# A change to a kernel

A Trainium2 kernel in raw Bass. Each change is traced through the code before it is run; then its result is given, and at the end why.

## The inputs

From the reference program:

~~~python
D_MODEL = 1024
BATCH = 1
SEQ = 1024
DEPTH = 1
POOL_WINDOWS = (2, 4, 8, 16)
POOL_GROUPS = len(POOL_WINDOWS)
POOL_WIDTH = D_MODEL // 2
POOL_GROUP_DIM = POOL_WIDTH // POOL_GROUPS
HEAD_DIM = 64
ATTN_WIDTH = D_MODEL // 2
N_HEADS = ATTN_WIDTH // HEAD_DIM
Q_BLOCK = 128
N_BRANCHES = 2
D_FF = ((8 * D_MODEL + 3 * 256 - 1) // (3 * 256)) * 256
RMS_EPS = 1e-6
IN_SPLITS = (POOL_WIDTH, ATTN_WIDTH, ATTN_WIDTH, ATTN_WIDTH, N_HEADS, D_MODEL, D_MODEL)
IN_WIDTH = sum(IN_SPLITS)
kernel_name = "hybrid_pool_fox_gated_block"
_drawn_inputs = setup_inputs
def setup_inputs(seed: int = 0) -> dict:
    key = jax.random.key(seed)
    ks = jax.random.split(key, 16)
    f32 = jnp.float32
    n = lambda k, shape, fan_in: jax.random.normal(k, shape, f32) * (fan_in ** -0.5)
    return {
        "x": jax.random.normal(ks[0], (BATCH, SEQ, D_MODEL), f32),
        "norm1_g": 1.0 + 0.02 * jax.random.normal(ks[1], (DEPTH, D_MODEL), f32),
        "w_in": n(ks[2], (DEPTH, D_MODEL, IN_WIDTH), D_MODEL),
        "b_forget": 2.0 + 0.5 * jax.random.normal(ks[3], (DEPTH, N_HEADS), f32),
        "pool_mix": n(ks[4], (DEPTH, POOL_GROUPS, POOL_GROUP_DIM, POOL_GROUP_DIM), POOL_GROUP_DIM),
        "pool_scale": 1.0 + 0.1 * jax.random.normal(ks[5], (DEPTH, POOL_WIDTH), f32),
        "w_pool_out": n(ks[6], (DEPTH, POOL_WIDTH, D_MODEL), POOL_WIDTH),
        "w_attn_out": n(ks[7], (DEPTH, ATTN_WIDTH, D_MODEL), ATTN_WIDTH),
        "w_out": n(ks[8], (DEPTH, D_MODEL, D_MODEL), D_MODEL),
        "norm2_g": 1.0 + 0.02 * jax.random.normal(ks[9], (DEPTH, D_MODEL), f32),
        "w_ffn_gate": n(ks[10], (DEPTH, D_MODEL, D_FF), D_MODEL),
        "w_ffn_up": n(ks[11], (DEPTH, D_MODEL, D_FF), D_MODEL),
        "w_ffn_down": n(ks[12], (DEPTH, D_FF, D_MODEL), D_FF),
        "norm_f_g": 1.0 + 0.02 * jax.random.normal(ks[13], (D_MODEL,), f32),
    }
def setup_inputs(seed=0):
    import zlib
    import numpy as np
    out = dict(_drawn_inputs(seed))
    spreads = {}
    factors = {'norm1_g': 4.346, 'norm2_g': 4.239, 'norm_f_g': 2.742}
    for name, (base, spread) in spreads.items():
        noise = np.random.default_rng([zlib.crc32(name.encode()), seed]).standard_normal(out[name].shape)
        drawn = base * np.exp(spread * noise) if base else spread * noise
        out[name] = __import__('jax').numpy.asarray(drawn.astype(out[name].dtype))
    for name, factor in factors.items():
        out[name] = (out[name] * factor).astype(out[name].dtype)
    return out
~~~

## The kernel

This version passes the check below. Parts that the changes do not touch are left out, as marked.

~~~python
import concourse.bass as bass
from concourse import mybir
from contextlib import ExitStack
P = 128
S = 1024
D = 1024
NT = S // P
KD = D // P
HALF = 512
BW = 512
NH = 8
DH = 64
NG = 4
DFF = 2816
KF = DFF // P
# ... lines 16 to 22 left out
VH = VF // 2
C_U3 = 14
C_GATE = C_U3 + 1
C_OUT = C_GATE + 3 * KD
C_FFN = C_OUT + 2 * KD
C_DOWN = C_FFN + 2 * KF
C_END = C_DOWN + 2 * KF
# ... lines 30 to 41 left out
def wait(eng, sem, value):
    if not isinstance(value, int) or value > 0:
        eng.wait_ge(sem, value)
def qk_units(p, n):
    return n + 1 if isinstance(p, int) and p == 0 else 6 * p - 1 + n
def fill_units(p, n, last):
    return 4 + 6 * 3 + n - 4 if last else 6 * p + 4 + n
def hybrid_block(nc, x, norm1_g, w_in, b_forget, pool_mix, pool_scale, w_pool_out, w_attn_out,
# ... lines 50 to 69 left out
    ctx = ExitStack()
    with ctx:
        base = -(-nc.sbuf_base // 32) * 32
        slab_words = (nc.sbuf_usable_end - base) // 4 // 8 * 8 - 16
        ctx.enter_context(nc.sbuf_tensor("slab", [P, slab_words], f32))
        end = base + slab_words * 4
        at = [base]
        def place(name, shape, dt=f32):
            n = 4
            for d in shape[1:]:
                n *= d
            t = nc.alloc_sbuf_tensor_at(name, shape, dt, offset=at[0])
            at[0] += -(-n // 32) * 32
            assert at[0] <= end, (name, at[0] - end)
            return t
# ... lines 85 to 94 stand in the diff
        u_st = place("u_st", [P, S])
        at[0] = gain_at
        gain = place("gain", [P, D])
        ident = place("ident", [P, P])
        ident_r = place("ident_r", [P, P], f32r)
        mask_f = place("mask_f", [P, P])
        mask_r = place("mask_r", [P, P], f32r)
        tri = place("tri", [P, P])
        ones = place("ones", [P, P])
        neg_half = place("neg_half", [P, 1])
        ssq = place("ssq", [P, 24])
        var = place("var", [P, 24])
        rstd = place("rstd", [P, 24])
        negmax = [place(f"negmax{i}", [P, 1]) for i in range(2)]
        rowsum = [place(f"rowsum{i}", [P, 1]) for i in range(2)]
# ... lines 110 to 112 left out
        phase = at[0]
        v_raw = place("v_raw", [P, NT, BW])
        after_v = at[0]
# ... lines 116 to 130 left out
        at[0] = after_v
# ... lines 132 to 145 left out
        at[0] = phase
# ... lines 147 to 150 left out
        after_branches = at[0]
# ... lines 152 to 157 left out
        pool_lo = [place(f"pool_lo{i}", [P, S], f32r) for i in range(2)]
        mix_raw = place("mix_raw", [P, NG, P])
        mix_hi = place("mix_hi", [P, NG, P], f32r)
        mix_lo = place("mix_lo", [P, NG, P], f32r)
        sig_p = place("sig_p", [P, S])
        sig_a = place("sig_a", [P, S])
        at_sig = at[0] - 2 * 4 * S
        at[0] = after_branches
        merged = place("merged", [P, KD, S])
        after_merged = at[0]
        at[0] = phase
        x2 = place("x2", [P, NT, D])
        xn2 = place("xn2", [P, NT, D])
        assert at[0] <= after_branches
        at[0] = after_merged
# ... lines 173 to 179 stand in the diff
        sig_g = [place(f"sig_g{i}", [P, HALF]) for i in range(2)]
        silu = [place(f"silu{i}", [P, HALF]) for i in range(2)]
        at[0] = after_prod
        lg_hi = [place(f"lg_hi{i}", [P, HALF], f32r) for i in range(2)]
        lg_lo = [place(f"lg_lo{i}", [P, HALF], f32r) for i in range(2)]
# ... lines 185 to 190 stand in the diff
            return ctx.enter_context(nc.semaphore(name))
        s_wraw = [sem(f"s_wraw{i}") for i in range(2)]
        s_whi, s_wlo = sem("s_whi"), sem("s_wlo")
        s_gain = sem("s_gain")
        s_const = sem("s_const")
        s_cid = sem("s_cid")
        s_x = [sem(f"s_x{i}") for i in range(2)]
        s_wv = [sem(f"s_wv{i}") for i in range(4)]
        s_wvhi, s_wvlo = sem("s_wvhi"), sem("s_wvlo")
        s_fb = sem("s_fb")
        s_sq, s_var, s_rstd = sem("s_sq"), sem("s_var"), sem("s_rstd")
        s_xn = sem("s_xn")
        s_tp = sem("s_tp")
        s_hshi, s_hthi = sem("s_hshi"), sem("s_hthi")
        s_hslo, s_htlo = sem("s_hslo"), sem("s_htlo")
# ... lines 206 to 230 left out
        s_sgp, s_sga, s_mul, s_mrg = sem("s_sgp"), sem("s_sga"), sem("s_mul"), sem("s_mrg")
        s_lhi, s_llo = sem("s_lhi"), sem("s_llo")
        s_kused, s_tile = sem("s_kused"), sem("s_tile")
        s_add = sem("s_add")
        s_xr = [sem(f"s_xr{i}") for i in range(2)]
        s_x2st = sem("s_x2st")
        s_xn2, s_tp2, s_h2hi, s_h2lo = sem("s_xn2"), sem("s_tp2"), sem("s_h2hi"), sem("s_h2lo")
# ... lines 238 to 243 left out
        def _(sp):
# ... lines 245 to 356 left out
            for n in range(2 * KD):
                rows_chunk(C_OUT + n, 0, wout_d, n % KD)
# ... lines 359 to 365 left out
                if 3 <= n < 3 + NT:
                    sp.dma_start(x2[:, n - 3, :], x_d[n - 3]).then_inc(s_xr[(n - 3) // 4], 16)
            load_cols(C_FFN, 0, wgate_d, 0)
            load_cols(C_FFN + 1, 0, wup_d, 0)
            for t in range(NT):
                wait(sp, s_add, 2 * (t + 1))
                sp.dma_start(x2_d[t], x2[:, t, :]).then_inc(s_x2st, 16)
            with sp.Fori(1, KF) as m:
                load_cols(C_FFN, 2 * m, wgate_d, m * P)
                load_cols(C_FFN + 1, 2 * m, wup_d, m * P)
            wait(sp, s_xn2, NT)
            sp.dma_start(gain[:], norm_f_g.partition_broadcast(P)).then_inc(s_gain, 16)
            def down_chunks(j0, j1, hh):
                with sp.Fori(j0, j1) as j:
                    for u in range(2):
                        rows_chunk(C_DOWN + KF * hh + u, 2 * j, wdown_d, 2 * j + u)
            down_chunks(0, KF // 2 - 3, 0)
            wait(sp, s_x2st, 16 * NT)
            wait(sp, s_prod, 2 * KF)
            for tt in range(4):
                sp.dma_start(y[:, tt, :], x2_d[tt]).then_inc(s_yld, 16)
            down_chunks(KF // 2 - 3, KF // 2, 0)
            down_chunks(0, KF // 2, 1)
            wait(sp, s_out[0], 16 * 4)
            wait(sp, s_out[1], 16 * 4)
        @block.gpsimd
# ... lines 392 to 399 stand in the diff
            def inv_root(n, col):
                wait(pool, s_var, n + 1)
                g.tensor_tensor(rstd[:, bass.ds(col, 1)], var[:, bass.ds(col, 1)], neg_half[:],
                                ALU.pow).then_inc(s_rstd, 1)
            g.memset(neg_half[:], -0.5).then_inc(s_cid, 1)
            g.memset(ident[:], 0.0).then_inc(s_cid, 1)
            pool.wait_ge(s_cid, 2)
            g.affine_select(out=ident[:], in_=ident[:], compare_op=ALU.not_equal, fill=1.0, base=0,
                            pattern=[[-1, P]], channel_multiplier=1).then_inc(s_const, 1)
            inv_root(0, 0)
            inv_root(1, 1)
            g.memset(mask_f[:], 0.0).then_inc(s_cid, 1)
            g.memset(tri[:], 1.0).then_inc(s_cid, 1)
            g.memset(ones[:], 1.0).then_inc(s_const, 1)
            g.memset(f_one[:], 1.0).then_inc(s_const, 1)
# ... lines 415 to 424 left out
            w_low(0)
            w_low(1)
            def stack_low(p, e):
# ... lines 428 to 430 left out
                if not isinstance(p, int) or 2 * p + e > 1:
# ... lines 432 to 447 left out
            w_low(2)
            stack_low(0, 0)
            w_low(3)
            wait(pool, s_wlo, 4)
            def attention(p, last):
                stack_low(p, 1)
                v_low(p, 1)
                if not last:
                    w_low(4, 4 * p, 512)
                    w_low(5, 4 * p, 512)
                    stack_low(p + 1, 0)
                    v_low(p + 1, 0)
                    w_low(6, 4 * p)
                    w_low(7, 4 * p)
                    wait(pool, s_wlo, 4 * p + 8)
                else:
                    for c in range(C_GATE + 1, C_GATE + 4):
                        w_low(c)
# ... lines 466 to 472 left out
                wait(pool, s_ahi, n + 1)
                g.tensor_tensor(a_lo[:, n, :], a_raw[n % 2][:], a_hi[:, n, :].bitcast(f32),
                                ALU.subtract).then_inc(s_alo, 1)
            for n in range(NG):
                a_low(n)
                if n == 1:
                    w_low(C_GATE + 4)
            for c in range(C_GATE + 5, C_GATE + 8):
                w_low(c)
            with pool.Fori(1, KD // 2) as j:
                for i in range(6):
                    w_low(C_GATE + 2 + i, 6 * j)
            for c in range(C_OUT + 2, C_FFN):
                w_low(c)
# ... lines 487 to 495 stand in the diff
            w_low(C_DOWN + 2)
            w_low(C_DOWN + 3)
            with pool.Fori(0, KF // 2 - 1) as j:
                w_low(C_DOWN + 4, 2 * j)
                w_low(C_DOWN + 5, 2 * j)
            for n in range(4):
                w_low(C_DOWN + KF + 2 + n)
                inv_root(16 + n, 16 + n)
            with pool.Fori(0, (KF - 6) // 2 - 1) as j:
                w_low(C_DOWN + KF + 6, 2 * j)
                w_low(C_DOWN + KF + 7, 2 * j)
            w_low(C_END - 2)
            w_low(C_END - 1)
            for n in range(4, 8):
                inv_root(16 + n, 16 + n)
        @block.scalar
        def _(act):
# ... lines 513 to 519 stand in the diff
                wait(act, s_tp, 2 * (2 * j + u - 1))
                a.activation(xn[u][:], xt[u][:], ACT.Square,
                             accum_out=ssq[:, bass.ds(2 * j + u, 1)]).then_inc(s_sq, 1)
            def high_h(j, u):
                t = 2 * j + u
                wait(act, s_v, t - 1)
                for b in range(2):
                    wait(act, s_tp, 2 * t + b + 1)
                    src = ps[:, 2 * u + b, :].rearrange("p (k n) -> p k n", n=P)
                    a.activation(hs_hi[u][:, 4 * b:4 * b + 4, :], src, ACT.Copy).then_inc(s_hshi, 1)
                    a.activation(h_hi[:, 4 * b:4 * b + 4, bass.ds(t * P, P)], src, ACT.Copy).then_inc(s_hthi, 1)
            def evac_v(j, u):
                t = 2 * j + u
                wait(act, s_v, t + 1)
                a.activation(v_raw[:, bass.ds(t, 1), 0:VH],
                             ps[:, 4 + 2 * u, 0:VH].rearrange("p (o n) -> p o n", o=1),
# ... lines 536 to 553 left out
            w_high(0)
            w_high(1)
# ... lines 556 to 562 left out
            def evac_qk(p, n, bank):
                wait(act, s_pj, qk_units(p, n))
                dst = (q_raw, k_raw)[n // 2]
                a.activation(dst[:, HALF * (n % 2):HALF * (n % 2) + HALF], ps[:, bank, :], ACT.Copy,
                             scale=(DH ** -0.5 if n < 2 else 1.0)).then_inc(s_pjev, 1)
            def evac_u(p, n, last):
# ... lines 569 to 572 left out
                a.activation(dst[:, HALF * (n % 2):HALF * (n % 2) + HALF], ps[:, 7, :],
# ... lines 574 to 599 left out
            def evac_t(p, s):
# ... lines 601 to 603 left out
                for r in range(ROUNDS[s]):
                    n = min(4, i + 1 - 4 * r)
                    wait(act, s_th, RPAIR * p + RSUM[s] + r + 1)
                    a.activation(pt_hi[:, 4 * r:4 * r + n, (i % 4) * P:(i % 4) * P + P],
                                 ps[:, 4, 0:n * P].rearrange("p (k n) -> p k n", n=P),
                                 ACT.Copy).then_inc(s_evh, 1)
            def evac_pv(p, g4):
                wait(act, s_pv, 4 * p + g4 + 1)
                wait(act, s_pvev, 4 * p + g4)
                a.activation(pv_tmp[:], ps[DH:2 * DH, 6, :], ACT.Copy).then_inc(s_pvt, 1)
            def f_high(b):
                act.wait_ge(s_frow, b + 1)
                a.activation(f_hi[:, 0, HALF * b:HALF * b + HALF].bitcast(f32r),
                             ps[0:NH, 1 + b, :], ACT.Copy).then_inc(s_fhi, 1)
# ... lines 618 to 624 left out
            w_high(2)
# ... lines 626 to 631 left out
            w_high(3)
# ... lines 633 to 636 left out
            def attention(p, last):
                for s in range(16):
# ... lines 639 to 644 left out
                    unit, _, until = (FILL_LAST if last else FILL).get(s, (0, 0, 0))
# ... lines 646 to 653 left out
                    if unit == 3:
                        w_high(5, 4 * p, 512)
# ... lines 656 to 660 left out
                    if last:
                        if unit in (5, 7, 9):
                            w_high(C_GATE + (unit - 3) // 2)
                        continue
                    if unit == 1:
                        w_high(4, 4 * p, 512)
                    if unit == 5:
                        w_high(6, 4 * p)
                        w_high(7, 4 * p)
# ... lines 670 to 679 left out
            for src, dst, done in ((q_raw, sig_p, s_sgp), (k_raw, sig_a, s_sga)):
                for b in range(2):
                    h = slice(HALF * b, HALF * b + HALF)
                    a.activation(dst[:, h], src[:, h], ACT.Sigmoid).then_inc(done, 1)
# ... lines 684 to 692 left out
            def pp_high(n):
                g = NG - 1 - n
                for b in range(2):
                    wait(act, s_mix, 2 * n + b + 1)
                    a.activation(pp_hi[:, g, HALF * b:HALF * b + HALF], ps[:, 6 - 2 * (n % 2) + b, :], ACT.Copy,
                                 scale=pscale[:, g:g + 1]).then_inc(s_pph, 1)
            def sigmoids(m, i):
                s_in, s_done, dst, bank = ((s_gp, s_sgp, sig_p, 0), (s_ga, s_sga, sig_a, 2))[i]
                for b in range(2):
                    wait(act, s_in, 2 * m + b - 1)
                    if b == 0:
                        wait(act, s_mrg, m)
                    a.activation(dst[:, HALF * b:HALF * b + HALF], ps[:, bank + b, :],
                                 ACT.Sigmoid).then_inc(s_done, 1)
            def gates(j, u):
                m, c = 2 * j + u, C_GATE + 3 * u
                for i in range(2):
                    sigmoids(m, i)
                    w_high(c + 2 + i, 6 * j)
                wait(act, s_ay, 2 * m + 2)
                w_high(c + 4, 6 * j)
# ... lines 714 to 717 left out
            w_high(C_GATE + 4)
# ... lines 719 to 724 left out
            w_high(C_GATE + 5)
# ... lines 726 to 729 left out
            w_high(C_GATE + 6)
# ... lines 731 to 733 left out
            w_high(C_GATE + 7)
# ... lines 735 to 737 left out
            def left_high(n, src, k, hh, dst):
                a.activation(dst[n % 2][:], src[:, k, HALF * hh:HALF * hh + HALF] if isinstance(k, int)
                             else src[:, bass.ds(k, 1), HALF * hh:HALF * hh + HALF].rearrange("p o n -> p (o n)"),
                             ACT.Copy).then_inc(s_lhi, 1)
            def norm_square(n, src, junk):
                wait(act, s_sq, n)
                a.activation(junk[:], src, ACT.Square, accum_out=ssq[:, n:n + 1]).then_inc(s_sq, 1)
            act.wait_ge(s_mrg, 2)
            left_high(0, merged, 0, 0, le_hi)
            left_high(1, merged, 1, 0, le_hi)
            for n in range(2 * KD - 2):
                if n == KD - 1:
                    wait(act, s_tile, 4)
                else:
                    wait(act, s_kused, n + 1 - n // KD)
                wait(act, s_mrg, min(n + 3, KD))
                left_high(n + 2, merged, (n + 2) % KD, (n + 2) // KD, le_hi)
                if n < 2 * KD - 3:
                    w_high(C_OUT + 2 + n)
                if n == 2 * KD - 4:
                    w_high(C_FFN - 1)
                if n in (8, 9, 10, 11):
                    wait(act, s_add, 2 * (n - 7))
                    norm_square(n, x2[:, n - 8, :], junk_e)
            def h2_high(t):
# ... lines 763 to 779 stand in the diff
                a.activation(sig_g[b][:], ps[:, 4 - 4 * (m % 2) + b, :], ACT.Sigmoid).then_inc(s_sig, 1)
            def ffn(m, dm, first=False):
                for b in range(2):
                    ffn_gate(m, dm, b, 0)
                    if first and b == 0:
                        for t in range(6, 8):
                            h2_high(t)
                w_high(C_FFN + 2 + 2 * m, 2 * dm)
                wait(act, s_fu, 2 * m + 2 * dm + 2)
                w_high(C_FFN + 3 + 2 * m, 2 * dm)
            ffn(0, 0, True)
            ffn(1, 0)
            with act.Fori(1, KF // 2) as j:
                ffn(0, 2 * j)
                ffn(1, 2 * j)
# ... lines 795 to 798 left out
            def down(n, dn, hh, k):
                wait(act, s_kused, used0 + n + 1 - hh + dn)
                left_high(n, prod, k, hh, lg_hi)
                w_high(C_DOWN + 2 + n, dn)
# ... lines 803 to 807 left out
            w_high(C_DOWN + KF)
            wait(act, s_tile, 8 + 4)
            left_high(1, prod, 1, 1, lg_hi)
            w_high(C_DOWN + KF + 1)
# ... lines 812 to 814 left out
            for i in range(6):
                down(KF + i, 0, 1, 2 + i)
                if i < 4:
                    wait(act, s_add, 16 + 2 * (i + 1))
                    norm_square(16 + i, y[:, i, :], junk_g)
# ... lines 820 to 826 left out
            w_high(C_END - 1)
            wait(act, s_kused, used0 + 2 * KF - 3)
            left_high(1, prod, KF - 1, 1, lg_hi)
            for t in range(4):
                wait(act, s_add, 16 + 2 * (5 + t))
                norm_square(20 + t, y[:, t, :], junk_g)
# ... lines 833 to 836 left out
        def _(dve):
            v = nc.vector
            def variance(n):
                wait(dve, s_sq, n + 1)
                v.tensor_scalar(var[:, bass.ds(n, 1)], ssq[:, bass.ds(n, 1)], 1.0 / D, EPS,
                                ALU.mult, ALU.add).then_inc(s_var, 1)
            def normalise(n, dst, src, done):
                wait(dve, s_rstd, n + 1)
                v.scalar_tensor_tensor(dst, src, rstd[:, bass.ds(n, 1)], gain[:],
                                       ALU.mult, ALU.mult).then_inc(done, 1)
            def norm_x(j, u):
                variance(2 * j + u)
                wait(dve, s_tp, 2 * (2 * j + u - 1))
                normalise(2 * j + u, xn[u][:], xt[u][:], s_xn)
            def low_h(j, u):
                t = 2 * j + u
                wait(dve, s_v, t - 1)
                for b in range(2):
                    wait(dve, s_hshi, 2 * t + b + 1)
                    wait(dve, s_hthi, 2 * t + b + 1)
                    v.tensor_tensor(hs_lo[u][:, 4 * b:4 * b + 4, :],
                                    ps[:, 2 * u + b, :].rearrange("p (k n) -> p k n", n=P),
# ... lines 859 to 861 left out
                v.tensor_copy(h_lo[:, :, bass.ds(t * P, P)], hs_lo[u][:].bitcast(f32)).then_inc(s_htlo, 1)
            def evac_v(j, u):
                t = 2 * j + u
                wait(dve, s_v, t + 1)
                v.tensor_copy(v_raw[:, bass.ds(t, 1), VH:BW],
                              ps[:, 5 + 2 * u, 0:BW - VH].rearrange("p (o n) -> p o n", o=1))
                v.tensor_copy(fz[:, bass.ds(t, 1), :],
                              ps[:, 5 + 2 * u, BW - VH:VH].rearrange("p (o n) -> p o n", o=1)).then_inc(s_vev_d, 1)
# ... lines 870 to 905 left out
            v.tensor_copy(fa[:], ps[:, 0, 0:NT * NH].rearrange("p (t h) -> p t h", h=NH)).then_inc(s_fz, 1)
            for b in range(2):
                dve.wait_ge(s_fhi, 2 * b + 2)
                dst = f_hi[:, 1, HALF * b:HALF * b + HALF]
                v.tensor_tensor(dst.bitcast(f32r), ps[0:NH, 1 + b, :], f_hi[:, 0, HALF * b:HALF * b + HALF],
# ... lines 911 to 946 left out
            def evac_t(p, s):
# ... lines 948 to 950 left out
                for r in range(ROUNDS[s]):
                    n = min(4, i + 1 - 4 * r)
                    wait(dve, s_tl, RPAIR * p + RSUM[s] + r + 1)
                    v.tensor_copy(pt_lo[:, 4 * r:4 * r + n, (i % 4) * P:(i % 4) * P + P],
                                  ps[:, 5, 0:n * P].rearrange("p (k n) -> p k n", n=P)).then_inc(s_evl, 1)
            def evac_pv(p, g4):
                wait(dve, s_pvt, 4 * p + g4 + 1)
                wait(dve, s_atst[g4 % 2], 16 * (2 * p + g4 // 2))
                v.tensor_tensor(at_st[g4 % 2][:], ps[0:DH, 6, :], pv_tmp[:], ALU.add).then_inc(s_pvev, 1)
# ... lines 960 to 993 left out
            def chain(ins):
                link[0] += 1
                ins.then_inc(s_dve, 1)
                dve.wait_ge(s_dve, link[0])
            def pp_low(n):
                g = NG - 1 - n
                for b in range(2):
                    wait(dve, s_pph, 2 * n + b + 1)
                    v.scalar_tensor_tensor(pp_lo[:, g, HALF * b:HALF * b + HALF],
                                           ps[:, 6 - 2 * (n % 2) + b, :], pscale[:, g:g + 1],
# ... lines 1004 to 1039 left out
            def merge(j):
                for u in range(2):
                    m = 2 * j + u
                    for s_in, s_gate, sig, bank in ((s_py, s_sgp, sig_p, 4), (s_ay, s_sga, sig_a, 6)):
                        for b in range(2):
# ... lines 1045 to 1047 left out
                            v.tensor_tensor(sig[:, h], ps[:, bank + b, :], sig[:, h], ALU.mult).then_inc(s_mul, 1)
                    wait(dve, s_mul, 4 * m + 4)
                    v.tensor_tensor(merged[:, bass.ds(m, 1), :],
                                    sig_p[:].rearrange("p (o n) -> p o n", o=1),
                                    sig_a[:].rearrange("p (o n) -> p o n", o=1), ALU.add).then_inc(s_mrg, 1)
            merge(0)
            with dve.Fori(1, KD // 2) as j:
                merge(j)
            def left_low(n, src, k, hh, hi, lo):
                s_ap = (src[:, k, HALF * hh:HALF * hh + HALF] if isinstance(k, int)
                        else src[:, bass.ds(k, 1), HALF * hh:HALF * hh + HALF].rearrange("p o n -> p (o n)"))
                v.tensor_tensor(lo[n % 2][:], s_ap, hi[n % 2][:].bitcast(f32), ALU.subtract).then_inc(s_llo, 1)
            def add_tile(t, n, dst):
                wait(dve, s_tile, n + 1)
                for f in range(2):
                    d = dst[:, HALF * f:HALF * f + HALF]
                    v.tensor_tensor(d, ps[:, 2 * (t % 4) + f, :], d, ALU.add).then_inc(s_add, 1)
            def h2_low(t):
                for b in range(2):
# ... lines 1067 to 1073 stand in the diff
            for n in range(2 * KD):
                dve.wait_ge(s_lhi, n + 1)
                left_low(n, merged, n % KD, n // KD, le_hi, le_lo)
                if n == KD:
                    dve.wait_ge(s_xr[0], 64)
                    dve.wait_ge(s_gain, 32)
                    for t in range(4):
                        add_tile(t, t, x2[:, t, :])
                if KD + 1 < n < KD + 6:
                    norm2(n - 2 - KD)
# ... lines 1084 to 1098 stand in the diff
                v.tensor_tensor(silu[b][:], ps[:, 4 - 4 * (m % 2) + b, :], sig_g[b][:], ALU.mult).then_inc(s_silu, 1)
            def prod_half(m, dm, b):
                wait(dve, s_fu, 2 * m + 2 * dm + b + 1)
                wait(dve, s_silu, 2 * m + 2 * dm + b + 1)
                v.tensor_tensor(prod[:, bass.ds(m + dm, 1), HALF * b:HALF * b + HALF],
                                ps[:, 6 - 4 * (m % 2) + b, :].rearrange("p (o n) -> p o n", o=1),
                                silu[b][:].rearrange("p (o n) -> p o n", o=1), ALU.mult).then_inc(s_prod, 1)
            def ffn(m, dm, first=False):
                if first:
                    silu_half(m, dm, 0)
                    for t in range(6, 8):
                        h2_low(t)
                    prod_half(m, dm, 0)
                    silu_half(m, dm, 1)
                    prod_half(m, dm, 1)
# ... lines 1114 to 1124 left out
            l0 = 2 * KD
            def down(n, dn, hh, k):
                wait(dve, s_lhi, l0 + n + dn + 1)
# ... lines 1128 to 1134 left out
            for t in range(4):
                add_tile(t, 8 + t, y[:, t, :])
            down(KF + 1, 0, 1, 1)
            def final(n, t):
                variance(16 + n)
# ... lines 1140 to 1148 left out
            add_tile(4, 12, y[:, 0, :])
            for t in range(4):
                if t < 3:
                    add_tile(5 + t, 13 + t, y[:, 1 + t, :])
                final(4 + t, t)
        @block.tensor
        def _(pe):
            mm = nc.tensor.matmul
            def group(bank, stats, movs, first=True, last=True):
                n = len(stats)
                for i in range(n):
                    ins = mm(bank, stats[i], movs[i], start=first and i == 0, stop=last and i == n - 1)
                return ins
            def three(wh, wl, hh, hl):
                return wh + wh + wl, hh + hl + hh
            def w_tiles(c, k0, n):
                cut = lambda t: [t[c % 2][:, P * k:P * k + P] for k in range(k0, k0 + n)]
                return cut(w_hi), cut(w_lo)
            def cols(hi, lo, b, n, k0=0):
                cut = lambda t: [t[:, k, HALF * b:HALF * b + HALF] for k in range(k0, k0 + n)]
                return cut(hi), cut(lo)
            def column_product(c, b, bank):
                return group(ps[:, bank, :], *three(*w_tiles(c, 0, KD), *cols(h_hi, h_lo, b, KD)))
            def transpose_x(j, u):
# ... lines 1173 to 1176 left out
                for b in range(2):
                    for k in range(4):
                        ins = nc.tensor.transpose(ps[:, 2 * u + b, P * k:P * k + P],
                                                  xn[u][:, (4 * b + k) * P:(4 * b + k + 1) * P], ident[:])
                    ins.then_inc(s_tp, 1)
            def v_product(j, u):
# ... lines 1183 to 1187 left out
                for k in range(KD):
                    if isinstance(t, int) and t == 0 and k % 2 == 0:
                        pe.wait_ge(s_wvlo, k // 2 + 1)
                    for i, (l, r) in enumerate(((hs_hi, wv_hi), (hs_hi, wv_lo), (hs_lo, wv_hi))):
                        for b in range(2):
                            ins = mm(ps[:, 4 + 2 * u + b, 0:VH], l[u][:, k, :], r[:, k, VH * b:VH * b + VH],
                                     start=(k == 0 and i == 0), stop=(k == KD - 1 and i == 2))
                ins.then_inc(s_v, 1)
# ... lines 1196 to 1212 left out
            for n in range(4):
                if n % 2 == 0:
                    wait(pe, s_wlo, 1 + n // 2)
                column_product(n // 2, n % 2, 7 - n).then_inc(s_pj, 1)
                if n == 0:
                    pe.wait_ge(s_fz, 4)
                    mm(ps[:, 0, 0:NT * NH], tri[:], fe[:].rearrange("p t h -> p (t h)"), start=True, stop=False)
                    for t in range(NT - 1):
                        rest = NT - 1 - t
                        ins = mm(ps[:, 0, NH * (t + 1):NH * NT].rearrange("p (t h) -> p t h", h=NH), ones[:],
                                 fe[:, t:t + 1, :].to_broadcast([P, rest, NH]),
                                 start=False, stop=(t == NT - 2))
                    ins.then_inc(s_fcum, 1)
                if n == 1:
                    pe.wait_ge(s_fz, 5)
                    for b in range(2):
                        for t in range(4):
                            ins = nc.tensor.transpose(ps[0:NH, 1 + b, P * t:P * t + P], fa[:, 4 * b + t, :], ident[:])
                        ins.then_inc(s_frow, 1)
            def scores(p, s):
# ... lines 1233 to 1242 left out
                for h in range(0, n, HALF):
                    w = min(HALF, n - h)
                    bank = ps[:, 2 * (s % 2) + h // HALF, :]
                    diag = h + w == n
                    mm(bank[:, 0:w], q1[e][:, qt], k1[e][:, h:h + w], start=True, stop=False)
                    ins = mm(bank[:, 0:w], q2[e][:, qt], k2[e][:, h:h + w], start=False, stop=not diag)
                    if diag:
                        ins = mm(bank[:, w - P:w], ident_r[:], mask_r[:], start=False, stop=True)
                ins.then_inc(s_s, 1)
            def transposes(p, s, r):
                i = s % 8
                n = min(4, i + 1 - 4 * r)
                for src, ready, free, done, bank in ((p_hi, s_phi, s_evh, s_th, 4), (p_lo, s_plo, s_evl, s_tl, 5)):
                    if r == 0:
                        wait(pe, ready, 16 * p + s + 1)
                    wait(pe, free, RPAIR * p + RSUM[s] + r)
                    for k in range(n):
                        ins = nc.tensor.transpose(ps[:, bank, P * k:P * k + P].bitcast(f32r),
                                                  src[s % 2][:, (4 * r + k) * P:(4 * r + k + 1) * P], ident_r[:])
                    ins.then_inc(done, 1)
            def values(p, s):
# ... lines 1264 to 1269 left out
                for x_, pt in enumerate((pt_hi, pt_lo)):
                    for k in range(nk):
                        q0 = max(0, k - 4 * g) * P
                        ins = mm(ps[:, 6, q0:HALF], vs[e][:, k, :], pt[:, k, q0:HALF],
                                 start=(x_ == 0 and k == 0), stop=(x_ == 1 and k == nk - 1))
                ins.then_inc(s_pv, 1)
            def fill(p, s, last):
# ... lines 1277 to 1283 left out
                if n < 4 or last:
                    st, mv = three(*w_tiles(n // 2 % 2, 0, KD), *cols(h_hi, h_lo, n % 2, KD))
                else:
                    st, mv = [], []
                    for k0 in range(0, KD, 4):
                        part = three(*w_tiles(k0 // 4, 0, 4), *cols(h_hi, h_lo, n % 2, 4, k0))
                        st, mv = st + part[0], mv + part[1]
                ins = group(ps[:, 7, :], st[a:b], mv[a:b], first=(a == 0), last=(b == 3 * KD))
                if b == 3 * KD:
                    ins.then_inc(s_pj, 1)
# ... lines 1294 to 1313 left out
            def mix(n):
                g = NG - 1 - n
                wait(pe, s_pvev, 16)
                wait(pe, s_pjev, fill_units(3, 10, True))
                wait(pe, s_mixlo, 1)
                wait(pe, s_plh, n + 1)
                wait(pe, s_pll, n + 1)
                wait(pe, s_pph, 2 * (n - 1))
                wait(pe, s_ppl, 2 * (n - 1))
                for b in range(2):
                    h = slice(HALF * b, HALF * b + HALF)
                    w, l = mix_hi[:, g, :], mix_lo[:, g, :]
                    hi, lo = pool_hi[n % 2][:, h], pool_lo[n % 2][:, h]
                    group(ps[:, 6 - 2 * (n % 2) + b, :], [w, w, l], [hi, lo, hi]).then_inc(s_mix, 1)
            pe.wait_ge(s_exp, 64)
            pe.wait_ge(s_evh, 4 * RPAIR)
            pe.wait_ge(s_evl, 4 * RPAIR)
# ... lines 1331 to 1337 stand in the diff
                hi, lo, done, bank = ((pp_hi, pp_lo, s_py, 4), (a_hi, a_lo, s_ay, 6))[i]
                for b in range(2):
                    group(ps[:, bank + b, :],
                          *three(*w_tiles(c, 4 * i, 4), *cols(hi, lo, b, 4))).then_inc(done, 1)
            gate(1, C_GATE + 2, 0, 0)
            mix(0)
            gate(1, C_GATE + 3, 0, 1)
            for n in range(1, NG):
                mix(n)
            wait(pe, s_wlo, C_GATE + 5)
            pe.wait_ge(s_alo, NG)
            pe.wait_ge(s_ppl, 2 * NG - 2)
            pe.wait_ge(s_pph, 2 * NG - 2)
            branch(C_GATE + 4, 1)
            pe.wait_ge(s_ppl, 2 * NG)
# ... lines 1353 to 1359 stand in the diff
                for u in range(2):
                    m, c = 2 * j + u, C_GATE + 3 * u
# ... lines 1362 to 1374 stand in the diff
                                 start=first and i == 0, stop=last and i == 2)
                return ins
            def row_step(n, c, lhi, llo, first, last, free=None):
                for t in range(4):
                    if free is not None:
                        free(t)
                    ins = row_tile(t, n, c, lhi, llo, first, last)
                    if last:
# ... lines 1383 to 1389 stand in the diff
                    row_tile(t, n, c, lhi, llo, False, False)
                    if t == 0:
# ... lines 1392 to 1397 stand in the diff
                else:
                    pe.wait_ge(s_mul, 4 * KD - 6 + 2 * t)
            for n in range(2 * KD - 2):
                pe.wait_ge(s_wlo, C_OUT + n + 1)
# ... lines 1402 to 1423 stand in the diff
                    wait(pe, s_silu if i == 0 else s_prod, 2 * m + 2 * dm - 2)
                    for b in range(2):
                        column_product(C_FFN + i, b, 4 - 4 * (m % 2) + 2 * i + b).then_inc(done, 1)
            for b in range(2):
                pe.wait_ge(s_h2lo, NT * (b + 1))
# ... lines 1429 to 1438 stand in the diff
                ffn(1, 2 * j)
            pe.wait_ge(s_prod, 2 * KF)
            l0 = 2 * KD
            def down(n, dn, first=False, last=False, free=None):
                wait(pe, s_wlo, C_DOWN + n + 1 + dn)
                wait(pe, s_llo, l0 + n + 1 + dn)
                row_step(n, C_DOWN + n, lg_hi, lg_lo, first, last, free)
            for hh in range(2):
                n0 = KF * hh
                down(n0, 0, first=True, free=(lambda t: pe.wait_ge(s_add, 18 + 2 * t)) if hh else None)
                down(n0 + 1, 0)
                with pe.Fori(1, KF // 2 - 1) as j:
                    down(n0, 2 * j)
                    down(n0 + 1, 2 * j)
                if hh == 0:
                    down(n0 + KF - 2, 0)
                    down(n0 + KF - 1, 0, last=True)
            row_end(2 * KF - 2, C_END - 2, lg_hi, lg_lo, l0)
# ... lines 1457 to 1472 left out
~~~

## The check

Each version is built for the chip and then run in the instruction-level simulator with its race detector on. The run must end, and the outputs must be finite and agree with the reference within bounds. A version can fail by a data race, a semaphore race, a deadlock, NaN or inf, wrong values, a read of memory that it has not written, or a refusal by the build. The simulator fills memory that was never written with NaN and refuses most reads of bytes that still belong to an earlier tile. The race detector takes semaphore waits and drains, with what follows from them, as order. Queue order serves between TensorE's matmuls and transposes, except in the row-tile case below; on another engine it does not order a compute instruction's write after an earlier compute instruction's read, whatever the distance. It also counts as data races, when nothing orders them, two engines on one PSUM bank and 32-partition quadrant, reads included; two matmuls from different row tiles of one tiling mode into one bank and quadrant; and two Pool instructions in which different Q7 cores both read or both write the same 16 partitions, the cores being counted from each operand's start partition. A wait on an engine's compute instruction covers its earlier compute instructions. Most reads of SBUF or PSUM bytes last written under another tensor's name are refused, padding included.

## Change 1, to the kernel above

~~~diff
--- before.py
+++ after.py
@@ -85,10 +85,7 @@
         w_raw = [place(f"w_raw{i}", [P, 1024]) for i in range(2)]
         w_hi = [place(f"w_hi{i}", [P, 1024], f32r) for i in range(2)]
         w_lo = [place(f"w_lo{i}", [P, 1024], f32r) for i in range(2)]
-        after_ring = at[0]
-        w_end_hi = place("w_end_hi", [P, 1024], f32r)
-        w_end_lo = place("w_end_lo", [P, 1024], f32r)
-        at[0] = after_ring
+        at_h = at[0]
         h_hi = place("h_hi", [P, KD, S], f32r)
         h_lo = place("h_lo", [P, KD, S], f32r)
         gain_at = at[0]
@@ -173,7 +170,9 @@
         le_hi = [place(f"le_hi{i}", [P, HALF], f32r) for i in range(2)]
         le_lo = [place(f"le_lo{i}", [P, HALF], f32r) for i in range(2)]
         junk_e = place("junk_e", [P, D])
-        assert at[0] <= at_sig
+        at_le = at[0]
+        last_e = [place(f"last_e{i}", [P, 1024], f32r) for i in range(2)]
+        assert at_le <= at_sig
         at[0] = phase
         prod = place("prod", [P, KF, S])
         after_prod = at[0]
@@ -185,6 +184,11 @@
         y = place("y", [P, 4, D])
         y_out = [place(f"y_out{i}", [P, D]) for i in range(2)]
         junk_g = place("junk_g", [P, D])
+        at[0] = at_h
+        last_g = [place(f"last_g{i}", [P, 1024], f32r) for i in range(2)]
+        last_chunk = {C_FFN - 1: last_e, C_END - 1: last_g}
+        def chunk_parts(c):
+            return last_chunk.get(c, (w_hi[c % 2], w_lo[c % 2]))
         ps = ctx.enter_context(nc.psum_tensor("ps", [P, 8, HALF], f32))
         ps_flat = ps[:].rearrange("p b n -> p (b n)")
         def sem(name):
@@ -392,8 +396,7 @@
         def _(pool):
             g = nc.gpsimd
             def w_low(c, dc=0, width=1024):
-                end = c in (C_FFN - 1, C_END - 1)
-                hi, lo = (w_end_hi, w_end_lo) if end else (w_hi[c % 2], w_lo[c % 2])
+                hi, lo = chunk_parts(c)
                 wait(pool, s_whi, c + 1 + dc)
                 g.tensor_tensor(lo[:, 0:width], w_raw[c % 2][:, 0:width], hi[:, 0:width].bitcast(f32),
                                 ALU.subtract).then_inc(s_wlo, 1)
@@ -487,9 +490,10 @@
                 if c - C_OUT - 2 >= 8 and c - C_OUT - 2 < 12:
                     inv_root(c - C_OUT - 2, c - C_OUT - 2)
             for n in range(4):
+                if n == 2:
+                    w_low(C_FFN)
                 inv_root(12 + n, 12 + n)
-                if n >= 2:
-                    w_low(C_FFN + n - 2)
+            w_low(C_FFN + 1)
             with pool.Fori(0, KF) as m:
                 w_low(C_FFN + 2, 2 * m)
                 w_low(C_FFN + 3, 2 * m)
@@ -513,7 +517,7 @@
             a = nc.scalar
             def w_high(c, dc=0, width=1024):
                 wait(act, s_wraw[c % 2], 32 * (c // 2 + 1) + 16 * dc)
-                hi = w_end_hi if c in (C_FFN - 1, C_END - 1) else w_hi[c % 2]
+                hi = chunk_parts(c)[0]
                 a.activation(hi[:, 0:width], w_raw[c % 2][:, 0:width], ACT.Copy).then_inc(s_whi, 1)
             def square(j, u):
                 wait(act, s_x[u], 16 * (j + 1))
@@ -763,17 +767,24 @@
                 for b in range(2):
                     wait(act, s_tp2, 2 * t + b + 1)
                     a.activation(h_hi[:, 4 * b:4 * b + 4, t * P:t * P + P],
-                                 ps[:, 2 * (t if t < 4 else t % 2) + b, :].rearrange("p (k n) -> p k n", n=P),
+                                 ps[:, 2 * (t % 2) + b, :].rearrange("p (k n) -> p k n", n=P),
                                  ACT.Copy).then_inc(s_h2hi, 1)
-            for t in range(4):
-                if t == 3:
-                    wait(act, s_tile, 8)
-                    w_high(C_FFN)
-                wait(act, s_add, 2 * (5 + t))
-                norm_square(12 + t, x2[:, 4 + t, :], junk_e)
+            def square2(t):
+                wait(act, s_add, 2 * (t + 1))
+                norm_square(8 + t, x2[:, t, :], junk_e)
+            square2(4)
+            h2_high(0)
+            square2(5)
+            h2_high(1)
+            square2(6)
+            wait(act, s_tile, 8)
+            w_high(C_FFN)
+            h2_high(2)
+            h2_high(3)
+            square2(7)
             w_high(C_FFN + 1)
-            for t in range(6):
-                h2_high(t)
+            h2_high(4)
+            h2_high(5)
             def ffn_gate(m, dm, b, n):
                 wait(act, s_fg, 2 * m + 2 * dm + b + 1)
                 wait(act, s_silu, 2 * m + 2 * dm + b - 1)
@@ -1067,7 +1078,7 @@
                     wait(dve, s_h2hi, 2 * t + b + 1)
                     hd = h_hi[:, 4 * b:4 * b + 4, t * P:t * P + P]
                     v.tensor_tensor(h_lo[:, 4 * b:4 * b + 4, t * P:t * P + P],
-                                    ps[:, 2 * (t if t < 4 else t % 2) + b, :].rearrange("p (k n) -> p k n", n=P),
+                                    ps[:, 2 * (t % 2) + b, :].rearrange("p (k n) -> p k n", n=P),
                                     hd.bitcast(f32), ALU.subtract).then_inc(s_h2lo, 1)
             def norm2(t):
                 normalise(KD + t, xn2[:, t, :], x2[:, t, :], s_xn2)
@@ -1084,15 +1095,17 @@
                 if KD < n < KD + 5:
                     variance(n - 1)
             dve.wait_ge(s_xr[1], 64)
-            for t in range(4):
-                add_tile(4 + t, 4 + t, x2[:, 4 + t, :])
-                if t:
-                    variance(KD + 3 + t)
-                    norm2(3 + t)
+            for t in range(4, 8):
+                add_tile(t, t, x2[:, t, :])
+                if t > 4:
+                    variance(KD + t - 1)
+                    h2_low(t - 5)
+            h2_low(3)
             variance(KD + 7)
-            norm2(7)
-            for t in range(6):
-                h2_low(t)
+            for t in range(4, 8):
+                norm2(t)
+            h2_low(4)
+            h2_low(5)
             def silu_half(m, dm, b):
                 wait(dve, s_sig, 2 * m + 2 * dm + b + 1)
                 wait(dve, s_prod, 2 * m + 2 * dm + b - 1)
@@ -1331,7 +1344,8 @@
             def gate(m, c, dc, i):
                 done, free, bank = ((s_gp, s_sgp, 0), (s_ga, s_sga, 2))[i]
                 wait(pe, s_wlo, c + 1 + dc)
-                wait(pe, free, 2 * m)
+                if not isinstance(m, int):
+                    wait(pe, free, 2 * m)
                 for b in range(2):
                     column_product(c, b, bank + b).then_inc(done, 1)
             def branch(c, i):
@@ -1353,7 +1367,7 @@
             pe.wait_ge(s_pph, 2 * NG)
             branch(C_GATE + 4, 0)
             wait(pe, s_wlo, C_GATE + 6)
-            wait(pe, s_mrg, 1)
+            wait(pe, s_mul, 4)
             branch(C_GATE + 5, 0)
             branch(C_GATE + 5, 1)
             with pe.Fori(1, KD // 2) as j:
@@ -1362,13 +1376,13 @@
                     gate(m, c, 6 * j, 0)
                     gate(m, c + 1, 6 * j, 1)
                     wait(pe, s_wlo, c + 3 + 6 * j)
-                    wait(pe, s_mrg, m)
+                    wait(pe, s_mul, 4 * m)
                     branch(c + 2, 0)
                     branch(c + 2, 1)
             def row_tile(t, n, c, lhi, llo, first, last):
                 cut = slice(P * t, P * t + P)
                 hi, lo = lhi[n % 2][:, cut], llo[n % 2][:, cut]
-                whi, wlo = (w_end_hi, w_end_lo) if c in (C_FFN - 1, C_END - 1) else (w_hi[c % 2], w_lo[c % 2])
+                whi, wlo = chunk_parts(c)
                 for i, (l, w) in enumerate(((hi, whi), (hi, wlo), (lo, whi))):
                     for f in range(2):
                         ins = mm(ps[:, 2 * t + f, :], l, w[:, HALF * f:HALF * f + HALF],
@@ -1383,7 +1397,7 @@
                         ins.then_inc(s_tile, 1)
                 if not last:
                     ins.then_inc(s_kused, 1)
-            def row_end(n, c, lhi, llo, l0=0):
+            def row_end(n, c, lhi, llo, l0=0, between=lambda t: None):
                 pe.wait_ge(s_wlo, c + 1)
                 pe.wait_ge(s_llo, l0 + n + 1)
                 for t in range(4):
@@ -1392,6 +1406,7 @@
                         pe.wait_ge(s_wlo, c + 2)
                         pe.wait_ge(s_llo, l0 + n + 2)
                     row_tile(t, n + 1, c + 1, lhi, llo, False, True).then_inc(s_tile, 1)
+                    between(t)
             def free_e(t):
                 if t < 2:
                     pe.wait_ge(s_sga, 2 * KD)
@@ -1402,22 +1417,21 @@
                 pe.wait_ge(s_llo, n + 1)
                 row_step(n, C_OUT + n, le_hi, le_lo, n % KD == 0, n % KD == KD - 1,
                          free_e if n == 0 else (lambda t: pe.wait_ge(s_add, 2 * t + 2)) if n == KD else None)
-            row_end(2 * KD - 2, C_OUT + 2 * KD - 2, le_hi, le_lo)
             def transpose_h2(t):
-                pair = t if t < 4 else t % 2
                 wait(pe, s_xn2, t + 1)
-                wait(pe, s_add, 2 * (5 + t) if t < 4 else 16)
-                if t >= 4:
-                    before = t - 4 if t < 6 else t - 2
-                    wait(pe, s_h2lo, 2 * (before + 1))
-                    wait(pe, s_h2hi, 2 * (before + 1))
+                if t < 2:
+                    wait(pe, s_add, 2 * (5 + t))
+                else:
+                    wait(pe, s_h2lo, 2 * (t - 1))
+                    wait(pe, s_h2hi, 2 * (t - 1))
                 for b in range(2):
                     for k in range(4):
-                        ins = nc.tensor.transpose(ps[:, 2 * pair + b, P * k:P * k + P],
+                        ins = nc.tensor.transpose(ps[:, 2 * (t % 2) + b, P * k:P * k + P],
                                                   xn2[:, t, (4 * b + k) * P:(4 * b + k + 1) * P], ident[:])
                     ins.then_inc(s_tp2, 1)
-            for t in range(6):
-                transpose_h2(t)
+            row_end(2 * KD - 2, C_OUT + 2 * KD - 2, le_hi, le_lo,
+                    between=lambda t: transpose_h2(t - 1) if t else None)
+            transpose_h2(3)
             def ffn(m, dm):
                 for i, done in enumerate((s_fg, s_fu)):
                     wait(pe, s_wlo, C_FFN + 2 * m + i + 1 + 2 * dm)
@@ -1429,10 +1443,17 @@
                 pe.wait_ge(s_h2hi, NT * (b + 1))
                 for i, done in enumerate((s_fg, s_fu)):
                     wait(pe, s_wlo, C_FFN + i + 1)
-                    column_product(C_FFN + i, b, 4 + 2 * i + b).then_inc(done, 1)
+                    wait(pe, s_add, 14 + 2 * i)
+                    st, mv = three(*w_tiles(C_FFN + i, 0, KD), *cols(h_hi, h_lo, b, KD))
+                    cut, bank = 3 * KD // 2, ps[:, 4 + 2 * i + b, :]
+                    group(bank, st[:cut], mv[:cut], last=False)
+                    if b == 0 and i == 1:
+                        transpose_h2(6)
+                        transpose_h2(7)
+                    group(bank, st[cut:], mv[cut:], first=False).then_inc(done, 1)
                     if b == 0 and i == 0:
-                        for t in range(6, 8):
-                            transpose_h2(t)
+                        transpose_h2(4)
+                        transpose_h2(5)
             ffn(1, 0)
             with pe.Fori(1, KF // 2) as j:
                 ffn(0, 2 * j)
~~~

### Trace

1. The diff, hunk by hunk.
- Layout: `w_end_hi/lo` go. `last_e` (2 x 4096 bytes) follows `junk_e`; `last_g` sits at `at_h`, the old address.
- `chunk_parts(c)` picks the operand pair in `w_low`, `w_high` and `row_tile`.
- Pool: `w_low(C_FFN)` moves before `inv_root(14,14)`; `w_low(C_FFN + 1)` comes after all four roots.
- ACT: squares 12 to 15, `w_high(C_FFN)`, `w_high(C_FFN + 1)` and `h2_high(0..5)` are interleaved; h2 banks become `2 * (t % 2) + b`.
- DVE: `h2_low(0..3)` moves among the adds; `norm2(4..7)` follows.
- PE gates: the `free` wait goes for integer m; branches wait `s_mul` instead of `s_mrg`.
- PE h2: transposes run inside `row_end`, and the first FFN products are split at 12 of 24 matmuls.

2. Constants: C_GATE = 15, C_OUT = 39, C_FFN = 55, C_DOWN = 99, C_END = 143. `last_chunk` keys are 54 and 142. No other call, looped ones included, has base c equal to either key, so the lookup matches the old test.

3. Does `last_e` fit, and whose bytes does it take? `assert at_le <= at_sig`, and `at_sig` is the start of `sig_p`. `sig_p` and `sig_a` take 2 * 4 * 1024 = 8192 bytes and `last_e` takes 8192, so it ends no later than `sig_a`. There is no growth. It lies above `merged`, `le_*` and `junk_e`, so no operand of the same phase is under it.

4. Who last touched those bytes? ACT writes `last_e[0]` in `w_high(C_FFN - 1)` at n = 12, after `wait(act, s_mrg, min(15, 8))` = 8. The eighth merge is the last reader of `sig_p/sig_a`, and every gate and branch product precedes it through `s_mul`, `s_py` and `s_ay`; the mix operands below `at_sig` were consumed before the branch products. Pool writes `last_e[1]` after `s_whi` 55, hence after ACT. PE reads after `s_wlo` 55. Both halves are written under their own name first. Later `y` or `y_out` may cover it: the `y` load waits `s_prod` 44, which follows `s_fu`, which PE raises after `row_end`. Closed.

5. `last_g` has the address of the old `w_end` pair. Chunk 142 is written after the FFN's `h_hi` reads (PE waits `s_prod` 44 before any down step, and ACT's late `s_kused` waits follow that). Closed.

6. Does dropping the `free` wait in `gate(1, C_GATE + 2, 0, 0)` and `gate(1, C_GATE + 3, 0, 1)` expose banks 0 to 3? The first two `s_sgp` and `s_sga` increments come from `for src, dst, done in ((q_raw, sig_p, s_sgp), (k_raw, sig_a, s_sga))`, which reads SBUF, not PSUM. Banks 0 to 3 held attention scores, and `pe.wait_ge(s_exp, 64)` is printed ahead of these calls. The exp lines are left out, but the removed wait was ACT's sigmoids, issued after those exps, and ordered no further PSUM reader. ACT's sigmoids for m = 1 wait `s_gp >= 2*1 + 0 - 1 = 1`, which agrees with gate counts starting at m = 1. In the loop m is an expression, so `wait(pe, free, 2 * m)` stays.

7. Does `wait(pe, s_mul, 4)` free banks 4 to 7? The four multiplies of merge 0 are the readers of banks 4, 5, 6, 7, and each increments `s_mul`. For m = 2 the wait is 8, for m = 7 it is 28: exactly the multiplies of all earlier m. The merge addition reads only SBUF, which PE does not write; ACT's overwrite of `sig` still waits `s_mrg`. Closed.

8. PE run from `row_end`. t = 0 gives `s_tile` 5. t = 1 gives 6, then `transpose_h2(0)` waits `s_xn2` 1 and `s_add` 10. t = 2 gives 7, then `transpose_h2(1)` waits 12. t = 3 gives 8, then `transpose_h2(2)` waits `s_h2lo` 2 and `s_h2hi` 2; `transpose_h2(3)` waits 4 and 4.
DVE: `add_tile(4)` needs `s_tile` 5 and reaches `s_add` 10; `add_tile(5)` needs 6 and reaches 12. `norm2(0..3)` ran at n = 10 to 13. So transposes 0 and 1 proceed.

9. Can the interleaving lock? ACT `square2(4)` needs `s_add` 10 and gives `s_sq` 13; DVE `variance(12)` needs 13. `h2_high(0)` needs `s_tp2` 2, then `h2_low(0)` gives `s_h2lo` 2. `add_tile(6)` needs `s_tile` 7, raised before transpose 1. `square2(5)` needs 12. `variance(13)` needs `s_sq` 14; `h2_high(1)` and `h2_low(1)` give 4. `square2(6)` needs 14. `wait(act, s_tile, 8)` is met by row tile 3, which PE issues after transpose 1 and before transpose 2. `add_tile(7)` needs 8; `variance(14)` needs `s_sq` 15, from `square2(6)`. `h2_high(2)` and `(3)` need `s_tp2` 6 and 8, whose transposes need `h2_low(0)` and `(1)` only. `square2(7)` needs `s_add` 16, reached before `h2_low(2)`; `variance(15)` then finds 16.
Pool: roots 12 and 13, then `s_whi` 56 from `w_high(C_FFN)`, which ACT issues without any need of roots 14 or 15. Roots 14 and 15 follow, then `s_whi` 57. `norm2(4..7)` waits `s_rstd` 13 to 16. No cycle.

10. Ring slots: `w_high(55)` overwrites `w_hi[1]`, last read as chunk 53 by `row_end`; `s_tile` 8 follows its last tile. `w_high(56)` and `w_low(56)` use slot 0, last read as chunk 52, earlier still. Chunk 54 is in `last_e`.

11. Does `h2_high(0)` overwrite something PE still reads in `row_end`? It writes `h_hi[:, 0..7, 0:128]`, bytes that held the old chunk 54. Now `chunk_parts(54)` is `last_e`, so no reader remains; the gate products ended before `s_mrg` 8. `h_lo` is likewise free.

12. The split product: b = 0 waits `s_h2lo` 8 and `s_h2hi` 8, from t = 0 to 3, the first 512 columns. Banks 4 and 5 wait `s_add` 14 (tile 6), banks 6 and 7 wait 16 (tile 7). Then transposes 4 and 5 need `s_h2lo` 6 and 8 and `s_xn2` 5 and 6; no need of chunk 56. With i = 1, bank 6 is half accumulated when transposes 6 and 7 enter banks 0 to 3, needing `s_h2lo` 10 and 12, from `h2_low(4)` and `(5)`; ACT issues `h2_high(4)` after `w_high(56)`, already passed.
Could the transposes disturb bank 6? The Trainium skill's PSUM page states that a starting matmul clears bits only in its own 2 KiB bank. The second half has `first=False`, so it adds.
ACT takes the first sigmoid on `s_fg` 1, then `h2_high(6)`, `(7)`; `prod_half` waits `s_fu` 1, given after the second half. b = 1 waits 16 and 16, which also frees banks 0 to 3 for `ffn(1, 0)`.

13. Bank sharing: ACT reads each h2 bank, increments `s_h2hi`, then DVE reads it; PE refills after both counts. The index `t % 2` is the same in all three places. `junk_e` rewrites wait `s_sq` n. `norm2(7)` reads its `x2` through `s_rstd` 16, which follows `s_add` 16. The order of the `x2` store against `prod` lies in omitted lines, but its DVE site is unchanged and `norm2` still precedes `prod`.

14. Nothing found fails. The riskiest new access is the early `h_hi` write during `row_end`, closed by `whi, wlo = chunk_parts(c)` naming `last_e`; next is bank reuse by transposes, closed by `wait(pe, s_h2lo, 2 * (t - 1))`. The forecast is a pass, with residual doubt over the omitted layout and attention lines.

Verdict before the run: it passes the check (chance of passing: 90 in 100).

### Result

The version passed the check.

## Why change 1 passed

A near version read memory that it had not written, or went out of bounds:

~~~text
RuntimeError: Attempt to read data for sbuf tensor w_end_hi_55 (id: 13) accessed memory that's potentially conflicting with
  - h_hi_57 (line 81, 
~~~

From that version to this one:

~~~diff
--- before.py
+++ after.py
@@ -86,8 +86,5 @@
         w_hi = [place(f"w_hi{i}", [P, 1024], f32r) for i in range(2)]
         w_lo = [place(f"w_lo{i}", [P, 1024], f32r) for i in range(2)]
-        after_ring = at[0]
-        w_end_hi = place("w_end_hi", [P, 1024], f32r)
-        w_end_lo = place("w_end_lo", [P, 1024], f32r)
-        at[0] = after_ring
+        at_h = at[0]
         h_hi = place("h_hi", [P, KD, S], f32r)
         h_lo = place("h_lo", [P, KD, S], f32r)
@@ -174,5 +171,7 @@
         le_lo = [place(f"le_lo{i}", [P, HALF], f32r) for i in range(2)]
         junk_e = place("junk_e", [P, D])
-        assert at[0] <= at_sig
+        at_le = at[0]
+        last_e = [place(f"last_e{i}", [P, 1024], f32r) for i in range(2)]
+        assert at_le <= at_sig
         at[0] = phase
         prod = place("prod", [P, KF, S])
@@ -186,4 +185,9 @@
         y_out = [place(f"y_out{i}", [P, D]) for i in range(2)]
         junk_g = place("junk_g", [P, D])
+        at[0] = at_h
+        last_g = [place(f"last_g{i}", [P, 1024], f32r) for i in range(2)]
+        last_chunk = {C_FFN - 1: last_e, C_END - 1: last_g}
+        def chunk_parts(c):
+            return last_chunk.get(c, (w_hi[c % 2], w_lo[c % 2]))
         ps = ctx.enter_context(nc.psum_tensor("ps", [P, 8, HALF], f32))
         ps_flat = ps[:].rearrange("p b n -> p (b n)")
@@ -393,6 +397,5 @@
             g = nc.gpsimd
             def w_low(c, dc=0, width=1024):
-                end = c in (C_FFN - 1, C_END - 1)
-                hi, lo = (w_end_hi, w_end_lo) if end else (w_hi[c % 2], w_lo[c % 2])
+                hi, lo = chunk_parts(c)
                 wait(pool, s_whi, c + 1 + dc)
                 g.tensor_tensor(lo[:, 0:width], w_raw[c % 2][:, 0:width], hi[:, 0:width].bitcast(f32),
@@ -515,5 +518,5 @@
             def w_high(c, dc=0, width=1024):
                 wait(act, s_wraw[c % 2], 32 * (c // 2 + 1) + 16 * dc)
-                hi = w_end_hi if c in (C_FFN - 1, C_END - 1) else w_hi[c % 2]
+                hi = chunk_parts(c)[0]
                 a.activation(hi[:, 0:width], w_raw[c % 2][:, 0:width], ACT.Copy).then_inc(s_whi, 1)
             def square(j, u):
@@ -1380,5 +1383,5 @@
                 cut = slice(P * t, P * t + P)
                 hi, lo = lhi[n % 2][:, cut], llo[n % 2][:, cut]
-                whi, wlo = (w_end_hi, w_end_lo) if c in (C_FFN - 1, C_END - 1) else (w_hi[c % 2], w_lo[c % 2])
+                whi, wlo = chunk_parts(c)
                 for i, (l, w) in enumerate(((hi, whi), (hi, wlo), (lo, whi))):
                     for f in range(2):
~~~

The easiest place to break is `row_end`. `transpose_h2(0)` now follows row tile 1, and `h2_high(0)` waits only for `s_tp2`, so ACT can write `h_hi` columns 0 to 127 while PE still has row tiles 2 and 3 to multiply by chunk 54. In the kernel before the change, `wait(act, s_tile, 8)` stood before every `h2_high`, and the transposes followed `row_end`, so no reader of chunk 54 was left.

Here `last_chunk = {C_FFN - 1: last_e, C_END - 1: last_g}` puts chunk 54 after `junk_e`, away from `h_hi`. `w_high(C_FFN - 1)` at n = 12 comes after `s_mrg` reaches 8, so the `sig_p` and `sig_a` bytes it may take are dead. Chunk 142 can stay at `at_h`, because all FFN reads of `h_hi` are over by then.

The near version kept `w_end_hi` at the start of `h_hi`, which is row k = 0. Its message says that a read of `w_end_hi` met bytes of `h_hi`. The reader is likely a `row_tile` matmul of tile 2 or 3, and the writer likely `h2_high(0)`; neither is named. The deciding rule is the check's: most reads of SBUF or PSUM bytes last written under another tensor's name are refused. The near version on a chip is not run; tiles 2 and 3 could multiply by overwritten weights.

The trace in hindsight. The forecast was right. Step 11 decided it, with step 4 giving the life of `last_e`. One phrase of step 11 is false: "`h_hi[:, 0..7, 0:128]`, bytes that held the old chunk 54". Each half is 1024 words, one k row, so only k = 0 and k = 1 held it. The waits of steps 8, 9 and 12 recount correctly: `s_add` 10 and 12, `s_tile` 8, `s_h2lo` 2 to 12, `s_whi` 57. Step 6 rested on left-out exp lines and step 13 on left-out lines; the pass settles both doubts for the simulator.

To carry over. When writes to a buffer are moved ahead of the end of an earlier loop, list every tensor placed over that buffer and check whether its last reader still comes first; if not, move it to bytes that are dead by then, or let the write wait for that reader.
